# A change to a kernel

A Trainium2 kernel in Tile. Each change is traced through the code before it is run; then its result is given, and at the end why.

## The inputs

From the reference program:

~~~python
D_MODEL = 1024
BATCH = 1
SEQ = 256
DEPTH = 2
N_MIXERS = 2
GRID_W = 64
Q_BLOCK = 128
EPS = 1e-6
A_HEAD_DIM = 64
A_N_HEADS = D_MODEL // (2 * A_HEAD_DIM)
A_ROT = A_HEAD_DIM // 4
ROPE_THETA_1D = 500000.0
B_HEAD_DIM = 128
B_N_HEADS = D_MODEL // B_HEAD_DIM
B_N_KV = max(1, B_N_HEADS // 4)
B_GROUP = B_N_HEADS // B_N_KV
ROPE_THETA_AXIAL = 10000.0
D_FF = -(-8 * D_MODEL // (3 * 256)) * 256
N_A_LAYERS = (DEPTH + 1) // 2
N_B_LAYERS = DEPTH // 2
DEPTH_2 = 1
GMLP_WIDTH = 768
GMLP_GROUPS = 4
GMLP_GROUP_DIM = GMLP_WIDTH // GMLP_GROUPS
GMLP_CHUNK = 128
HEAD_DIM = 64
HEADS_PER_GROUP = 4
DILATED_GROUPS = ((128, 1), (512, 4), (2048, 16))
N_ATTN_GROUPS = 3
N_ATTN_HEADS = N_ATTN_GROUPS * HEADS_PER_GROUP
ATTN_WIDTH = N_ATTN_HEADS * HEAD_DIM
ATTN_OUT_WIDTH = HEADS_PER_GROUP * HEAD_DIM
ATTN_BLOCK = 128
ROPE_THETA = 500000.0
ROT_DIM = HEAD_DIM // 4
N_BRANCHES = 2
IN_WIDTH = 2 * GMLP_WIDTH + 3 * ATTN_WIDTH + N_BRANCHES * D_MODEL
D_FF_2 = 2816
def setup_inputs(seed=0):
    out = dict(first_inputs(seed))
    for name, value in second_inputs(seed + 1).items():
        if name != "x":
            out[name + "_2"] = value
    return out
def setup_inputs(seed=0):
    import zlib
    import numpy as np
    out = dict(_drawn_inputs(seed))
    spreads = {}
    factors = {'ada_b': 2.785,
     'norm1_g': 8.0,
     'norm2_g': 5.829,
     'a_lam_q1': 3.585,
     'a_lam_k1': 8.0,
     'a_lam_q2': 8.0,
     'a_subln_g': 8.0,
     'b_qnorm_g': 8.0,
     'b_knorm_g': 8.0,
     'mix_norm_g_2': 4.736,
     'gmlp_norm_g_2': 8.0,
     'ffn_norm_g_2': 10.926,
     'conv_b_2': 31.464,
     'final_norm_g_2': 8.064}
    for name, (base, spread) in spreads.items():
        noise = np.random.default_rng([zlib.crc32(name.encode()), seed]).standard_normal(out[name].shape)
        drawn = base * np.exp(spread * noise) if base else spread * noise
        out[name] = __import__('jax').numpy.asarray(drawn.astype(out[name].dtype))
    for name, factor in factors.items():
        out[name] = (out[name] * factor).astype(out[name].dtype)
    return out
~~~

## The kernel

This version passes the check below. Parts that the changes do not touch are left out, as marked.

~~~python
import math
from contextlib import ExitStack
import numpy as np
import concourse.bass as bass
import concourse.tile as tile
from concourse import mybir
from concourse._compat import with_exitstack
F32 = mybir.dt.float32
F32R = mybir.dt.float32r
I32 = mybir.dt.int32
AF = mybir.ActivationFunctionType
ALU = mybir.AluOpType
AX = mybir.AxisListType
PSUM = bass.MemoryType.PSUM
S = 256
UN = 1024
RB = 10
LIFT = 0
TM = 2
LAG = (2, 1, 1)
PACE0 = 1.0
RATE0 = 1.2
EXTRA = 7
HOLD = 4
SPLIT = 5
PRE = 4
D = 1024
KC = 8
FC = 22
EPS = 1e-6
EPS2 = EPS * EPS
PI_LO = float(np.nextafter(np.float32(math.pi), np.float32(0)))
NEG = -1e30
COLS = {}
# ... lines 35 to 42 left out
NCOL = _n
ROWS = {}
# ... lines 45 to 48 left out
NROW = _n
CONS = {}
# ... lines 51 to 54 left out
NCON = _n
class Stream:
    def __init__(self, tc, nc, units, whole, raw_p, hi_p, lo_p, rb, ahead):
        self.whole = whole
        self.tc, self.nc, self.units = tc, nc, units
        self.hold = []
        self.raw_p, self.hi_p, self.lo_p = raw_p, hi_p, lo_p
        self.rb, self.ahead = rb, ahead
        self.ndma = 0
        self.nconv = 0
        self.raw, self.hi, self.lo = {}, {}, {}
        self.cur = -1
    def dma(self, upto):
        while self.ndma <= min(upto, len(self.units) - 1):
            j = self.ndma
            ap = self.units[j]
            n = ap.shape[1]
            t = self.raw_p.tile([128, UN], F32, tag="raw", name="raw")
            self.last_dma = self.nc.sync.dma_start(out=t[:, :n], in_=ap)
            self.raw[j] = t
            self.ndma += 1
    def conv(self, upto, prefetch=True):
        while self.nconv <= min(upto, len(self.units) - 1):
# ... lines 78 to 85 left out
            hi = self.hi[j] = self.hi_p.tile([128, UN], F32R, tag="hi", name="hi")
            lo = self.lo[j] = self.lo_p.tile([128, UN], F32R, tag="lo", name="lo")
# ... lines 88 to 93 left out
    def behind(self):
        st = ExitStack()
        for i in self.hold:
            st.enter_context(self.tc.issue_after(i))
        return st
    def next_raw(self, ahead=None, prefetch=True):
        self.cur += 1
        self.conv(self.cur + (self.ahead if ahead is None else ahead), prefetch)
        return self.raw.pop(self.cur)
    def next(self, ahead=None):
        self.cur += 1
        self.conv(self.cur + (self.ahead if ahead is None else ahead))
        return self.hi.pop(self.cur), self.lo.pop(self.cur)
class Lane:
    def __init__(self, tc, width, lift=0):
        self.tc, self.width, self.lift = tc, width, lift
        self.pace, self.credit = 1.0, 0.0
        self.wait, self.act, self.done = [], [], set()
    def step(self, gen):
        with self.tc.high_priority(offset=min(self.lift, self.tc.cur_priority)) if self.lift else ExitStack():
            next(gen)
    def add(self, gen, deps=(), front=False):
        key = object()
        self.wait.insert(0 if front else len(self.wait), (key, gen, deps))
        return key
    def tick(self):
# ... lines 120 to 139 left out
    def busy(self):
        return bool(self.wait or self.act)
    def finish(self, keys):
        while not all(k in self.done for k in keys):
            self.tick()
@with_exitstack
def fused_blocks_kernel(ctx, tc, A, out):
    nc = tc.nc
    V, SC, T, G = nc.vector, nc.scalar, nc.tensor, nc.gpsimd
    uid = iter(range(1000))
    def pool(name, bufs=1, **kw):
        return ctx.enter_context(tc.tile_pool(name=name, bufs=bufs, **kw))
# ... lines 152 to 161 left out
    class Phase:
        def __init__(self):
            self.st = ExitStack()
            self.pools = {}
        def __enter__(self):
            return self
        def __exit__(self, *a):
            return self.st.__exit__(*a)
        def tile(self, shape, dt, tag, bufs=1):
            if tag not in self.pools:
                self.pools[tag] = self.st.enter_context(tc.tile_pool(name=f"ph_{tag}_{next(uid)}", bufs=bufs))
            return self.pools[tag].tile(shape, dt, tag=tag, name=tag)
    def mmb():
        return mm_p.tile([128, 512], F32, tag="mm", name="mm")
    def atb():
        return at_p.tile([128, 512], F32, tag="at", name="at")
    def scb():
        return sc_p.tile([128, 512], F32, tag="sc", name="sc")
    def f32(ap):
        return ap.bitcast(F32)
    units = []
    whole = set(range(2 * SPLIT))
    def add_units(name, part=None, first_whole=False):
        ap = A[name]
        if first_whole:
            whole.update((len(units), len(units) + 1))
        for i in part or range(ap.shape[0]):
            if ap.shape[2] <= UN:
                units.append(ap[i])
                continue
            o = 0
            for k in (8, 7, 7):
                units.append(ap[i, :, o:o + k * 128])
                o += k * 128
# ... lines 196 to 213 left out
    W = Stream(tc, nc, units, whole, raw_p, hi_p, lo_p, RB, 3)
    cb = cst.tile([128, D], F32, name="cb")
    nc.sync.dma_start(out=cb, in_=A["c"].broadcast_to([128, D]))
    cols = cst.tile([128, NCOL], F32, name="cols")
    SC.dma_start(out=cols, in_=A["cols"])
    x = per.tile([128, KC, S], F32, name="x")
    for i in range(0, KC, 4):
        nc.sync.dma_start(out=x[:, i:i + 4], in_=A["x"][:, i:i + 4])
    pos = cst.tile([128, 2], I32, name="pos")
    cons = cst.tile([128, NCON], F32, name="cons")
    rows = cst.tile([128, NROW], F32, name="rows")
    def late_inputs():
        nc.sync.dma_start(out=cons, in_=A["cons"])
        nc.sync.dma_start(out=rows, in_=A["rows"].broadcast_to([128, NROW]))
        nc.sync.dma_start(out=pos, in_=A["pos"])
    def col(name, i=0, n=None):
        o, w = COLS[name]
        return cols[:, o + i:o + (w if n is None else i + n)]
    def row(name):
        o, w = ROWS[name]
        return rows[:, o:o + w]
    def con(name):
        o, w = CONS[name]
        return cons[:, o:o + w]
    ident = con("ident")
    onesD = cst.tile([128, 128], F32, name="onesD")
    V.memset(onesD, 1.0 / D)
    epsc = cst.tile([128, 1], F32, name="epsc")
    V.memset(epsc, EPS)
    eps2c = cst.tile([128, 1], F32, name="eps2c")
    V.memset(eps2c, EPS2)
    epsD = cst.tile([128, 128], F32, name="epsD")
    V.memset(epsD, EPS / D)
    mod = [cst.tile([128, 48], F32, name=f"mod{i}") for i in range(2)]
    ada_raw = {}
    early = ctx.enter_context(ExitStack())
    ada_p = early.enter_context(tc.tile_pool(name="adap", bufs=6))
    def ada_dma(l, u):
        t = ada_p.tile([128, D], F32, tag="ada", name="ada")
        with tc.issue_after(W.last_dma.ins) if W.ndma else ExitStack():
            nc.sync.dma_start(out=t, in_=A[f"ada{l}"][u])
        ada_raw[l, u] = t
    def ada_dot(l, u):
        w = ada_raw.pop((l, u))
        with tc.issue_after(W.last_lo.ins) if hasattr(W, "last_lo") else ExitStack(), W.behind():
            V.tensor_tensor_reduce(
                out=w, in0=w, in1=cb, scale=1.0, scalar=0.0, op0=ALU.mult, op1=ALU.add,
                accum_out=mod[l][:, u:u + 1],
            )
    adab = [col("adab0"), col("adab1")]
    modv = [cst.tile([128, 48], F32, name=f"modv{i}") for i in range(2)]
    def pair(t, base):
        return t[:, base:base + 16].rearrange("p (k two) -> p k two", two=2)
    def mod_shift_scale(l, base, g, k0, n):
        m, b, v = pair(mod[l], base), pair(adab[l], base), pair(modv[l], base)
        ks = slice(k0, k0 + n)
        V.tensor_tensor(v[:, ks, :], m[:, ks, :], b[:, ks, :], op=ALU.add)
        V.scalar_tensor_tensor(v[:, ks, 1], v[:, ks, 1], 1.0, g[:, ks], op0=ALU.add, op1=ALU.mult)
    def mod_gate(l, base, n=8):
        V.tensor_tensor(modv[l][:, base:base + n], mod[l][:, base:base + n], adab[l][:, base:base + n], op=ALU.add)
    def scale_col(l, base, k):
        return modv[l][:, base + 2 * k + 1:base + 2 * k + 2]
    def shift_col(l, base, k):
        return modv[l][:, base + 2 * k:base + 2 * k + 1]
    def gate_col(l, base, c):
        return modv[l][:, base + c:base + c + 1]
    tab = {"load": None, "used": []}
    def table(name):
        with ExitStack() as st:
            for i in tab["used"]:
                st.enter_context(tc.issue_after(i))
            tab["load"] = SC.preload_act_table_set(name).ins
        tab["used"] = [tab["load"]]
    def lut(*a, **k):
        with tc.issue_after(tab["load"]):
            i = SC.activation(*a, **k)
        tab["used"].append(i.ins)
        return i
    LNEXP, SILU, GELU, EXPTANH = "natural_log_exp_and_others", "silu_and_others", "gelu_and_others", "exp_and_others"
    def mm3(o, sh, sl, mh, ml, start, stop):
        T.matmul(o, lhsT=sh, rhs=mh, start=start, stop=False)
        T.matmul(o, lhsT=sh, rhs=ml, start=False, stop=False)
        T.matmul(o, lhsT=sl, rhs=mh, start=False, stop=stop)
    def rsqrt_refine(y, neg_half_a, tmp, out_y):
        V.tensor_tensor(tmp, y, y, op=ALU.mult)
        V.tensor_tensor(tmp, tmp, neg_half_a, op=ALU.mult)
        return V.scalar_tensor_tensor(out_y, tmp, 1.5, y, op0=ALU.add, op1=ALU.mult)
    hh = per.tile([128, KC, S], F32R, name="hh")
    hl = per.tile([128, KC, S], F32R, name="hl")
    xs = per.tile([128, KC, S + 1], F32, name="xs")
    nst = {}
    def square_into(key, c, scale=None):
        if not nst["pe"] and c in (0, KC - 1):
            sq = nrm.tile([128, S], F32, tag="acc" + key, name="acc", bufs=2)
        else:
            sq = sq_p.tile([128, S], F32, tag="sq", name="sq")
# ... lines 310 to 324 left out
    def sum_sq(terms):
        ss = atb()[:, :S]
        ms = [(w, sq) for w, key in terms for sq in nst[key]]
        for n, (w, sq) in enumerate(ms):
            T.matmul(ss, lhsT=w, rhs=sq, start=n == 0, stop=n == len(ms) - 1)
        return ss
    def rstd_from(ss, bias=None, out_tag="rs_o"):
        y = nrm.tile([128, S], F32, tag="rs_y", name="rs_y")
        a = nrm.tile([128, S], F32, tag="rs_a", name="rs_a")
        tmp = nrm.tile([128, S], F32, tag="rs_t", name="rs_t")
        o = nrm.tile([128, S], F32, tag=out_tag, name="rs_o", bufs=2 if out_tag == "accf" else 1)
        lut(y, ss, AF.Ln, bias=bias or epsc)
        lut(y, y, AF.Exp, scale=-0.5)
        V.tensor_scalar(a, ss, -0.5, -0.5 * (EPS2 if bias is eps2c else EPS), op0=ALU.mult, op1=ALU.add)
        rsqrt_refine(y, a, tmp, o)
        return o
    def scale_chunk(c, scale, shift):
        if scale is not None:
            SC.activation(xs[:, c, :S], x[:, c, :], AF.Copy, scale=scale(c))
        if shift is not None:
            SC.copy(xs[:, c, S:], shift(c))
    def update_x(c, ps, gate, scale=None, shift=None):
        if gate is None:
            V.tensor_tensor(x[:, c, :], ps, x[:, c, :], op=ALU.add)
        else:
            V.scalar_tensor_tensor(x[:, c, :], ps, gate, x[:, c, :], op0=ALU.mult, op1=ALU.add)
        square_into("m", c)
        scale_chunk(c, scale, shift)
    def normed(r, shift):
        for c in range(KC):
            t = sq_p.tile([128, S], F32, tag="sq", name="sq")
            V.tensor_tensor(t, xs[:, c, :S], r, op=ALU.mult)
            if shift is None:
                i = SC.copy(hh[:, c, :], t)
                j = V.tensor_tensor(hl[:, c, :], t, f32(hh[:, c, :]), op=ALU.subtract)
            else:
                i = SC.activation(hh[:, c, :], t, AF.Identity, bias=shift(c))
                j = V.scalar_tensor_tensor(hl[:, c, :], t, shift(c), f32(hh[:, c, :]), op0=ALU.add, op1=ALU.subtract)
            if c == HOLD:
                W.hold = [i.ins, j.ins]
    def finish_norm(shift, first=None):
        ss = nst["ss"] if nst["pe"] else sum_sq([(onesD, "m")])
        nst["pe"] = False
        r = rstd_from(ss)
        o = first(shift) if first else None
        normed(r, shift)
        return r, o
    att = Lane(tc, 4, LIFT)
    ada = Lane(tc, 1)
    rate = [1.0, 0.0]
    def tick():
        att.tick()
        rate[1] += rate[0]
        while rate[1] >= 1.0:
            rate[1] -= 1.0
            ada.tick()
    need = {}
    def ada_job(l, us, after):
        def g():
            for i, u in enumerate(us):
                for v in us[i:i + 4]:
                    if (l, v) not in ada_raw:
                        ada_dma(l, v)
                ada_dot(l, u)
                yield
            after()
        return g()
    def evac_rope(ph, bank, cc, ss_):
        tm = ph.tile([128, 2, 4, 64], F32, "tm", TM)
        b = bank.rearrange("p (t n e) -> p t n e", t=2, n=4)
        SC.copy(tm[:, :, :, 16:], b[:, :, :, 16:])
        ra = ph.tile([128, 2, 4, 16], F32, "ra")
        rb = ph.tile([128, 2, 4, 16], F32, "rb")
        cb_ = cc.unsqueeze(2).to_broadcast([128, 2, 4, 16])
        s1 = ss_[:, :, 0:8].unsqueeze(2).to_broadcast([128, 2, 4, 8])
        s2 = ss_[:, :, 8:16].unsqueeze(2).to_broadcast([128, 2, 4, 8])
        V.tensor_tensor(ra, b[:, :, :, 0:16], cb_, op=ALU.mult)
        V.tensor_tensor(rb[:, :, :, 0:8], b[:, :, :, 8:16], s1, op=ALU.mult)
        V.tensor_tensor(rb[:, :, :, 8:16], b[:, :, :, 0:8], s2, op=ALU.mult)
        V.tensor_tensor(
            tm[:, :, :, 0:16].rearrange("p t n e -> p (t n) e"),
            ra.rearrange("p t n e -> p (t n) e"), rb.rearrange("p t n e -> p (t n) e"), op=ALU.add,
        )
        return tm.rearrange("p t n e -> p t (n e)")
    def split_bank(bank, n, hi, lo):
        SC.copy(hi, bank[:, :n])
        V.tensor_tensor(lo, bank[:, :n], f32(hi), op=ALU.subtract)
    def trans2f(ph, tm, tag, bufs=2):
        bk = atb()
        for j in range(2):
            for t in range(2):
                T.transpose(bk[:, j * 256 + t * 128:j * 256 + t * 128 + 128], tm[:, t, j * 128:(j + 1) * 128], ident)
        o = ph.tile([128, 2, 256], F32, tag, bufs)
        SC.copy(o.rearrange("p j q -> p (j q)"), bk)
        return o
    def trans_wf(ph, p):
        bk = atb()
        for kt in range(2):
            for qt in range(2):
                T.transpose(bk[:, kt * 256 + qt * 128:kt * 256 + qt * 128 + 128], p[:, qt, kt * 128:kt * 128 + 128], ident)
        o = ph.tile([128, 2, 256], F32, "wT", 2)
        SC.copy(o.rearrange("p j q -> p (j q)"), bk)
        return o
    ropea_c = con("ropea")[:, 0:32].rearrange("p (t e) -> p t e", t=2)
    ropea_s = con("ropea")[:, 32:64].rearrange("p (t e) -> p t e", t=2)
    def proj_tok(bank):
        for u in range(2):
            wh, wl = W.next()
            w_h = wh.rearrange("p (k n) -> p k n", k=4)
            w_l = wl.rearrange("p (k n) -> p k n", k=4)
            for t in range(2):
                ts_ = slice(t * 128, t * 128 + 128)
                for k in range(4):
                    kk = 4 * u + k
                    mm3(bank[:, t * 256:t * 256 + 256], hh[:, kk, ts_], hl[:, kk, ts_], w_h[:, k], w_l[:, k],
                        kk == 0 and t == 0, kk == KC - 1 and t == 1)
            tick()
    def proj_feat(o, wh, wl, k0, kn, mh, ml, first, last):
        for k in range(kn):
            ks = slice(k * 128, k * 128 + 128)
            mm3(o, wh[:, ks], wl[:, ks], mh[:, k0 + k], ml[:, k0 + k], first and k == 0, last and k == kn - 1)
    def out_proj(oh, ol, hk, preps, l, gbase):
        acc = None
        held = []
        for h in range(8):
            if acc is None:
                att.finish(preps)
                acc = [mmb() for _ in range(4)]
            att.finish([hk[h]])
            wh, wl = W.next(ahead=3 if h < 6 else 8 - h)
            if h < 6:
                for c in range(KC):
                    cs = slice(c * 128, c * 128 + 128)
                    mm3(acc[c // 2][:, (c % 2) * 256:(c % 2) * 256 + 256], wh[:, cs], wl[:, cs], oh[:, h], ol[:, h], h == 0 and c % 2 == 0, False)
                tick()
            else:
                held.append((wh, wl))
        ada.finish([need[f"g1{l}"], need[f"s2{l}"]])
        rate[0] = 0.0
        nst["pe"] = True
        for b in range(4):
            for c in (2 * b, 2 * b + 1):
                cs = slice(c * 128, c * 128 + 128)
                for j in range(2):
                    wh, wl = held[j]
                    mm3(acc[b][:, (c % 2) * 256:(c % 2) * 256 + 256], wh[:, cs], wl[:, cs], oh[:, 6 + j], ol[:, 6 + j], False, j == 1 and c % 2 == 1)
            for c in (2 * b, 2 * b + 1):
                update_x(c, acc[b][:, (c % 2) * 256:(c % 2) * 256 + 256], gate_col(l, gbase, c),
                         lambda c: scale_col(l, 24, c), lambda c: shift_col(l, 24, c))
    def ffn_in_first(shift):
        n = S if shift is None else S + 1
        bs = mmb(), mmb()
        for u in range(2):
            w = W.next_raw().rearrange("p (k s n) -> p k s n", k=4, s=2)
            for k in range(4):
                kk = 4 * u + k
                for s in range(2):
                    T.matmul(bs[s][:, :n], lhsT=w[:, k, s], rhs=xs[:, kk, :n], start=kk == 0, stop=kk == KC - 1)
        return bs
# ... lines 484 to 511 left out
    def swiglu(shift, upd, needs):
        r, bs = finish_norm(shift, ffn_in_first)
        table(SILU)
        with Phase() as ph:
            ffh = ph.tile([128, FC, S], F32R, "ffh")
            ffl = ph.tile([128, FC, S], F32R, "ffl")
            for f in range(FC):
                sg = ph.tile([128, S], F32, "sg", 2)
                pr = ph.tile([128, S], F32, "pr", 2)
                if f == 0:
                    sh = ph.tile([128, 2], F32, "sh")
                    for b, o, z in zip(bs, (sg, pr), (sh[:, 0:1], sh[:, 1:2])):
                        SC.copy(z, b[:, S:S + 1])
                        V.tensor_tensor(o, b[:, :S], r, op=ALU.mult)
                    lut(sg, sg, AF.Silu, bias=sh[:, 0:1])
                    V.scalar_tensor_tensor(pr, pr, sh[:, 1:2], sg, op0=ALU.add, op1=ALU.mult)
                else:
                    b = ffn_in()
                    lut(sg, b[:, :S], AF.Silu)
                    V.tensor_tensor(pr, b[:, S:], sg, op=ALU.mult)
                SC.copy(ffh[:, f], pr)
                V.tensor_tensor(ffl[:, f], pr, f32(ffh[:, f]), op=ALU.subtract)
                tick()
            ada.finish([need[n] for n in needs])
            table(LNEXP)
            ffn_out(ffh, ffl, upd)
    cc2 = cst.tile([128, 2, 16], F32, name="cc2")
    ss2 = cst.tile([128, 2, 16], F32, name="ss2")
    def rope_tables():
        rp = cst.tile([128, 2, 16], F32, name="rp")
        rn = cst.tile([128, 2, 16], F32, name="rn")
        rh = cst.tile([128, 2, 16], F32R, name="rh")
        rl = cst.tile([128, 2, 16], F32, name="rl")
        rm = cst.tile([128, 2, 16], F32, name="rm")
        posf = cst.tile([128, 2], F32, name="posf")
# ... lines 547 to 573 left out
        V.tensor_tensor(rm, rm, rp, op=ALU.max)
# ... lines 575 to 581 left out
    def start_dma(k):
        if k < KC:
            ada_dma(0, 2 * k)
            ada_dma(0, 2 * k + 1)
            W.dma(2 * k + 1)
            if 1 <= k <= EXTRA:
                ada_dma(0, 15 + k)
# ... lines 589 to 593 left out
    def layer0():
        ph = Phase()
        banks = [b() for b in (atb, mmb, mmb, scb) * 2]
        for k in range(KC):
# ... lines 598 to 607 left out
            V.scalar_tensor_tensor(h, x[:, k, :], sc, r0, op0=ALU.mult, op1=ALU.mult)
            SC.activation(hh[:, k, :], h, AF.Identity, bias=sh)
            V.tensor_scalar(h, h, sh, None, op0=ALU.add)
            V.tensor_tensor(hl[:, k, :], h, f32(hh[:, k, :]), op=ALU.subtract)
            for g in range(2):
                split = k >= SPLIT
                w = W.next(ahead=0) if split else W.next_raw(0, False)
                for t in range(2):
                    ts_ = slice(t * 128, t * 128 + 128)
                    for j in range(4):
                        o = banks[4 * g + j][:, t * 256:t * 256 + 256]
                        js = slice(j * 256, j * 256 + 256)
                        a, z = k == 0 and t == 0, k == KC - 1 and t == 1
                        if split:
                            mm3(o, hh[:, k, ts_], hl[:, k, ts_], w[0][:, js], w[1][:, js], a, z)
                        else:
                            T.matmul(o, lhsT=xs[:, k, ts_], rhs=w[:, js], start=a, stop=z)
        for u in range(16, 16 + RB):
# ... lines 626 to 628 left out
        lamt = cst.tile([128, 8], F32, name="lamt")
        lj = cst.tile([128, 64], F32, name="lj")
        lrow = row("lam").rearrange("p (f e) -> p f e", f=4)
        for i in range(2):
            V.tensor_tensor_reduce(
                out=lj, in0=lrow[:, 2 * i], in1=lrow[:, 2 * i + 1], scale=1.0, scalar=0.0,
                op0=ALU.mult, op1=ALU.add, accum_out=lamt[:, i:i + 1],
            )
        LAM0 = 0.8 - 0.6 * math.exp(0.0)
        gsub = cst.tile([128, 1], F32, name="gsub")
        V.tensor_scalar(gsub, col("subg"), 1.0 - LAM0, None, op0=ALU.mult)
        lut(lamt[:, 2:4], lamt[:, 0:2], AF.Exp)
        V.tensor_tensor(lamt[:, 4:5], lamt[:, 3:4], lamt[:, 2:3], op=ALU.subtract)
        V.tensor_scalar(lamt[:, 5:6], lamt[:, 4:5], -LAM0, None, op0=ALU.add)
        neglam = lamt[:, 5:6]
        oh = ph.tile([128, 8, S], F32R, "oh")
        ol = ph.tile([128, 8, S], F32R, "ol")
        grp = {}
        vts = {}
        def prep_a(g, q, k):
            qt = evac_rope(ph, q, ropea_c, ropea_s)
            kt = evac_rope(ph, k, ropea_c, ropea_s)
            yield
            grp[g] = trans2f(ph, qt, "qT", 4), trans2f(ph, kt, "kT", 4)
        def prep_v(g, v):
            vts[g] = xs[:, 2 * g:2 * g + 2, :S]
            SC.copy(vts[g], v.rearrange("p (t e) -> p t e", t=2))
        def head_a(h):
            g, j = divmod(h, 2)
            qT, kT = grp[g]
            bks = [scb(), scb()]
            for qt in range(2):
                qs = slice(qt * 128, qt * 128 + 128)
                for c in range(2):
                    rs_ = slice(64 * c, 64 * c + 64)
                    T.matmul(bks[c][:, qt * 256:qt * 256 + 256], lhsT=qT[rs_, j, qs], rhs=kT[rs_, j], start=qt == 0, stop=qt == 1)
            st = ph.tile([128, 24], F32, "st", 4)
            p = ph.tile([128, 4, 256], F32, "p", 3)
            for c in range(2):
                V.tensor_reduce(st[:, 2 * c:2 * c + 2], bks[c].rearrange("p (q k) -> p q k", q=2), axis=AX.X, op=ALU.max)
            V.tensor_scalar(st[:, 4:8], st[:, 0:4], -0.125, None, op0=ALU.mult)
            for c in range(2):
                for qt in range(2):
                    i = 2 * c + qt
                    lut(p[:, i], bks[c][:, qt * 256:qt * 256 + 256], AF.Exp, bias=st[:, 4 + i:5 + i], scale=0.125,
                        accum_out=st[:, 8 + i:9 + i])
            V.reciprocal(st[:, 12:14], st[:, 10:12])
            V.scalar_tensor_tensor(st[:, 12:14], st[:, 12:14], neglam, st[:, 8:10], op0=ALU.mult, op1=ALU.mult)
            for qt in range(2):
                V.scalar_tensor_tensor(p[:, qt], p[:, 2 + qt], st[:, 12 + qt:13 + qt], p[:, qt], op0=ALU.mult, op1=ALU.add)
            V.scalar_tensor_tensor(st[:, 14:16], st[:, 8:10], EPS, st[:, 8:10], op0=ALU.mult, op1=ALU.mult)
            for _ in range(LAG[0]):
                yield
            wT = trans_wf(ph, p)
            for _ in range(LAG[1]):
                yield
            while g not in vts:
                yield
            vt = vts[g]
            av = atb()[:, :256].rearrange("p (t e) -> p t e", t=2)
            for qt in range(2):
                for kt in range(2):
                    T.matmul(av[:, qt], lhsT=wT[:, kt, qt * 128:qt * 128 + 128], rhs=vt[:, kt, j * 128:j * 128 + 128],
                             start=qt == 0 and kt == 0, stop=qt == 1 and kt == 1)
            ao = ph.tile([128, 2, 128], F32, "ao", 2)
            for qt in range(2):
                SC.activation(ao[:, qt], av[:, qt], AF.Square, accum_out=st[:, 16 + qt:17 + qt])
            V.scalar_tensor_tensor(st[:, 16:18], st[:, 16:18], 1.0 / 128, st[:, 14:16], op0=ALU.mult, op1=ALU.add)
            lut(st[:, 18:20], st[:, 16:18], AF.Ln)
            lut(st[:, 18:20], st[:, 18:20], AF.Exp, scale=-0.5)
            V.tensor_scalar(st[:, 16:18], st[:, 16:18], -0.5, None, op0=ALU.mult)
            rsqrt_refine(st[:, 18:20], st[:, 16:18], st[:, 20:22], st[:, 22:24])
            for qt in range(2):
                SC.activation(ao[:, qt], av[:, qt], AF.Copy, scale=st[:, 22 + qt:23 + qt])
            for _ in range(LAG[2]):
                yield
            bk = atb()[:, :S]
            for qt in range(2):
                T.transpose(bk[:, qt * 128:qt * 128 + 128], ao[:, qt], ident)
            SC.activation(oh[:, h, :], bk, AF.Copy, scale=gsub)
            V.scalar_tensor_tensor(ol[:, h, :], bk, gsub, f32(oh[:, h, :]), op0=ALU.mult, op1=ALU.subtract)
        gk = {}
        hk = {}
# ... lines 712 to 719 left out
        att.tick()
        need["g10"] = ada.add(ada_job(0, list(range(16 + EXTRA, 24)), lambda: mod_gate(0, 16)))
        need["s20"] = ada.add(ada_job(0, list(range(24, 40)), lambda: mod_shift_scale(0, 24, col("n2g0"), 0, 8)))
        rate[0] = RATE0
        for g in range(4):
# ... lines 725 to 727 left out
        with ph:
            out_proj(oh, ol, hk, [], 0, 16)
        att.pace = 1.0
    layer0()
    need["g20"] = ada.add(ada_job(0, list(range(40, 48)), lambda: mod_gate(0, 40)))
    need["s11"] = ada.add(ada_job(1, list(range(0, 16)), lambda: mod_shift_scale(1, 0, col("n1g1"), 0, 8)))
    need["g11"] = ada.add(ada_job(1, list(range(16, 24)), lambda: mod_gate(1, 16)))
    need["s21"] = ada.add(ada_job(1, list(range(24, 40)), lambda: mod_shift_scale(1, 24, col("n2g1"), 0, 8)))
    need["g21"] = ada.add(ada_job(1, list(range(40, 48)), lambda: mod_gate(1, 40)))
    rate[0] = 0.72
    swiglu(lambda c: shift_col(0, 24, c), lambda c, b: update_x(c, b, gate_col(0, 40, c), lambda c: scale_col(1, 0, c)),
           ("g20", "s11"))
    finish_norm(lambda c: shift_col(1, 0, c))
    rb_c = con("ropeb")[:, 0:256].rearrange("p (t r e) -> p t r e", t=2, r=2)
    rb_s = con("ropeb")[:, 256:512].rearrange("p (t r e) -> p t r e", t=2, r=2)
    def layer1(ph):
        def norm_rope(bank, g):
            b = bank.rearrange("p (t n e) -> p t n e", t=2, n=2)
            tm = ph.tile([128, 2, 2, 128], F32, "tm", 2)
            st = ph.tile([128, 16], F32, "st2", 3)
            sqj = ph.tile([128, 128], F32, "sqj")
            for t in range(2):
                for n in range(2):
                    i = 2 * t + n
                    SC.activation(sqj, b[:, t, n], AF.Square, accum_out=st[:, i:i + 1])
            V.tensor_scalar(st[:, 4:8], st[:, 0:4], 1.0 / 128, EPS, op0=ALU.mult, op1=ALU.add)
            lut(st[:, 8:12], st[:, 4:8], AF.Ln)
            lut(st[:, 8:12], st[:, 8:12], AF.Exp, scale=-0.5)
            V.tensor_scalar(st[:, 4:8], st[:, 4:8], -0.5, None, op0=ALU.mult)
            rsqrt_refine(st[:, 8:12], st[:, 4:8], st[:, 12:16], st[:, 0:4])
            for t in range(2):
                for n in range(2):
                    i = 2 * t + n
                    V.scalar_tensor_tensor(tm[:, t, n], b[:, t, n], st[:, i:i + 1], g, op0=ALU.mult, op1=ALU.mult)
            ra = ph.tile([128, 2, 2, 64], F32, "ra")
            rb = ph.tile([128, 2, 2, 64], F32, "rb")
            for t in range(2):
                v = tm[:, t].rearrange("p n (r e) -> p n r e", r=2)
                cc = rb_c[:, t].unsqueeze(1).to_broadcast([128, 2, 2, 64])
                s1 = rb_s[:, t, :, 0:32].unsqueeze(1).to_broadcast([128, 2, 2, 32])
                s2 = rb_s[:, t, :, 32:64].unsqueeze(1).to_broadcast([128, 2, 2, 32])
                V.tensor_tensor(ra, v, cc, op=ALU.mult)
                V.tensor_tensor(rb[:, :, :, 0:32], v[:, :, :, 32:64], s1, op=ALU.mult)
                V.tensor_tensor(rb[:, :, :, 32:64], v[:, :, :, 0:32], s2, op=ALU.mult)
                V.tensor_tensor(v, ra, rb, op=ALU.add)
            return tm.rearrange("p t n e -> p t (n e)")
        kv = {}
        grp = {}
        def prep_k(bank):
            kt = norm_rope(bank, row("kng"))
            yield
            kv["k"] = trans2f(ph, kt, "k1", 1)
        def prep_v(bank):
            kv["v"] = ph.tile([128, 2, 256], F32, "v1")
            SC.copy(kv["v"].rearrange("p t e -> p (t e)"), bank)
            yield
        def prep_q(g, bank):
            qt = norm_rope(bank, row("qng"))
            yield
            grp[g] = trans2f(ph, qt, "qT", 4)
        BS = 128 ** -0.5
        oh1 = ph.tile([128, 8, S], F32R, "oh")
        ol1 = ph.tile([128, 8, S], F32R, "ol")
        def head_b(h):
            g, j = divmod(h, 2)
            qT, kT, vt = grp[g], kv["k"], kv["v"]
            n = h // 4
            bk = scb()
            p = ph.tile([128, 2, 256], F32, "p", 3)
            st = ph.tile([128, 8], F32, "st", 4)
            for qt in range(2):
                T.matmul(bk[:, qt * 256:qt * 256 + 256], lhsT=qT[:, j, qt * 128:qt * 128 + 128], rhs=kT[:, n],
                         start=qt == 0, stop=qt == 1)
            V.tensor_reduce(st[:, 0:2], bk.rearrange("p (c k) -> p c k", c=2), axis=AX.X, op=ALU.max)
            V.tensor_scalar(st[:, 2:4], st[:, 0:2], -BS, None, op0=ALU.mult)
            for qt in range(2):
                lut(
                    p[:, qt], bk[:, qt * 256:qt * 256 + 256], AF.Exp, bias=st[:, 2 + qt:3 + qt], scale=BS,
                    accum_out=st[:, 4 + qt:5 + qt],
                )
            V.reciprocal(st[:, 6:8], st[:, 4:6])
            for qt in range(2):
                V.tensor_scalar(p[:, qt], p[:, qt], st[:, 6 + qt:7 + qt], None, op0=ALU.mult)
            yield
            wT = trans_wf(ph, p)
            yield
            av = atb()[:, :S]
            for kt in range(2):
                T.matmul(av, lhsT=vt[:, kt, n * 128:n * 128 + 128], rhs=wT[:, kt], start=kt == 0, stop=kt == 1)
            SC.copy(oh1[:, h, :], av)
            V.tensor_tensor(ol1[:, h, :], av, f32(oh1[:, h, :]), op=ALU.subtract)
        hk = {}
        qk_ = []
# ... lines 821 to 826 left out
        for g in range(4):
            b = mmb()
            proj_tok(b)
            q = att.add(prep_q(g, b), front=True)
            qk_.append(q)
            for j in range(2):
                hk[2 * g + j] = att.add(head_b(2 * g + j), (q, *kk))
        out_proj(oh1, ol1, hk, qk_, 1, 16)
    with Phase() as ph1:
        layer1(ph1)
    ada.add(rope_tables())
    rate[0] = 0.72
    gfm = cst.tile([128, 8], F32, name="gfm")
    V.tensor_tensor(gfm, col("fing"), col("mixg"), op=ALU.mult)
    def upd_final(c, b):
        xc = x[:, c, :]
        V.scalar_tensor_tensor(xc, b, gate_col(1, 40, c), xc, op0=ALU.mult, op1=ALU.add)
        square_into("m", c)
        square_into("f", c, scale=col("fing", c, 1))
        scale_chunk(c, lambda c: gfm[:, c:c + 1], None)
    swiglu(lambda c: shift_col(1, 24, c), upd_final, ("g21",))
    while ada.busy():
        ada.tick()
    early.close()
    mix = [(onesD, "f"), (epsD, "m")]
    r12 = rstd_from(sum_sq(mix), eps2c)
    rcol = cst.tile([128, 2], F32, name="rcol")
    mcol = atb()[:, 0:2]
    ms = [(w, sq, t) for w, key in mix for sq in nst[key] for t in range(2)]
    for n, (w, sq, t) in enumerate(ms):
        T.matmul(mcol[:, t:t + 1], lhsT=sq[:, t * 128:t * 128 + 128], rhs=w[:, 0:1], start=n == 0, stop=n == len(ms) - 1)
    rct = cst.tile([128, 6], F32, name="rct")
    lut(rct[:, 0:2], mcol, AF.Ln, bias=eps2c)
    lut(rct[:, 0:2], rct[:, 0:2], AF.Exp, scale=-0.5)
    V.tensor_scalar(rct[:, 2:4], mcol, -0.5, -0.5 * EPS2, op0=ALU.mult, op1=ALU.add)
    rsqrt_refine(rct[:, 0:2], rct[:, 2:4], rct[:, 4:6], rcol)
# ... lines 863 to 875 left out
    yah = ph2.tile([128, 6, S], F32R, "yah")
    yal = ph2.tile([128, 6, S], F32R, "yal")
    v2h = ph2.tile([128, 2, 768], F32R, "v2h")
    v2l = ph2.tile([128, 2, 768], F32R, "v2l")
    ybh = ph2.tile([128, 2, S], F32R, "ybh")
    ybl = ph2.tile([128, 2, S], F32R, "ybl")
    with Phase() as ph:
        wsm = ph.tile([128, 4, 128], F32, "wsm")
        wsh = ph.tile([128, 4, 128], F32R, "wsh")
        wsl = ph.tile([128, 4, 128], F32R, "wsl")
        gmg = ph.tile([128, 768], F32, "gmg")
        G.dma_start(out=wsm, in_=A["wsp"])
        G.dma_start(out=gmg, in_=A["gmg"].broadcast_to([128, 768]))
# ... lines 889 to 892 left out
        V.tensor_tensor(wsl, wsm, f32(wsh), op=ALU.subtract)
        vz = ph.tile([128, 2, 768], F32, "vz")
        uz = ph.tile([128, 2, 768], F32, "uz")
        vnh = ph.tile([128, 2, 768], F32R, "vnh")
        vnl = ph.tile([128, 2, 768], F32R, "vnl")
# ... lines 898 to 907 left out
        def spatial():
            st = ph.tile([128, 16], F32, "st2")
            sj = ph.tile([128, 768], F32, "sj")
# ... lines 911 to 943 left out
        for i in range(3):
            b = mmb()
            proj_tok(b)
            bs3 = b.rearrange("p (t n) -> p t n", t=2)
            vs = slice(i * 256, i * 256 + 256)
            SC.copy(v2h[:, :, vs], bs3)
            V.tensor_tensor(v2l[:, :, vs], bs3, f32(v2h[:, :, vs]), op=ALU.subtract)
        att.finish([sp])
    def attention2(ph):
        qk2 = {}
        masks = ph.tile([128, 1152], F32, "masks")
        G.dma_start(out=masks, in_=A["masks"])
        mask0, mask1 = masks[:, 0:384], masks[:, 384:1152]
        def prep_c(p, g, bank):
            tm = evac_rope(ph, bank, cc2, ss2)
            yield
            bk = atb()
            for j in range(2):
                for t in range(2):
                    T.transpose(bk[:, j * 256 + t * 128:j * 256 + t * 128 + 128], tm[:, t, j * 128:(j + 1) * 128], ident)
            hi = ph.tile([128, 512], F32R, f"c{g}h")
            lo = ph.tile([128, 512], F32R, f"c{g}l")
            split_bank(bk, 512, hi, lo)
            qk2[p, g] = hi.rearrange("p (j q) -> p j q", j=2), lo.rearrange("p (j q) -> p j q", j=2)
        def slot_c(s):
            p, j = divmod(s, 2)
            rs_ = slice(64 * j, 64 * j + 64)
            st = ph.tile([128, 16], F32, "st2", 2)
            e0 = ph.tile([128, 384], F32, "e0")
            e1 = ph.tile([128, 768], F32, "e1")
            b0 = scb()
            for g in range(3):
                hi, lo = qk2[p, g]
                mm3(b0[:, g * 128:g * 128 + 256], hi[rs_, 0, 0:128], lo[rs_, 0, 0:128], hi[rs_, 1], lo[rs_, 1], True, True)
            V.tensor_tensor_reduce(out=e0, in0=b0[:, :384], in1=mask0, scale=1.0, scalar=-3e38, op0=ALU.add, op1=ALU.max,
                                   accum_out=st[:, 0:1])
            b1 = scb()
            b2 = scb()
            for g in range(3):
                hi, lo = qk2[p, g]
                o = b1[:, g * 256:g * 256 + 256] if g < 2 else b2[:, :256]
                mm3(o, hi[rs_, 0, 128:256], lo[rs_, 0, 128:256], hi[rs_, 1], lo[rs_, 1], True, True)
            V.tensor_tensor_reduce(out=e1[:, :512], in0=b1, in1=mask1[:, :512], scale=1.0, scalar=-3e38, op0=ALU.add,
                                   op1=ALU.max, accum_out=st[:, 1:2])
            V.tensor_tensor_reduce(out=e1[:, 512:], in0=b2[:, :256], in1=mask1[:, 512:], scale=1.0, scalar=-3e38,
                                   op0=ALU.add, op1=ALU.max, accum_out=st[:, 2:3])
            V.tensor_tensor(st[:, 1:2], st[:, 1:2], st[:, 2:3], op=ALU.max)
            V.tensor_scalar(st[:, 2:4], st[:, 0:2], -0.125, None, op0=ALU.mult)
            lut(e0, e0, AF.Exp, bias=st[:, 2:3], scale=0.125, accum_out=st[:, 4:5])
            lut(e1, e1, AF.Exp, bias=st[:, 3:4], scale=0.125, accum_out=st[:, 5:6])
            V.reciprocal(st[:, 6:8], st[:, 4:6])
            V.tensor_scalar(e0, e0, st[:, 6:7], None, op0=ALU.mult)
            V.tensor_scalar(e1, e1, st[:, 7:8], None, op0=ALU.mult)
            yield
            for g in range(3):
                hi = ph.tile([128, 2, S], F32R, "wzh", 2)
                lo = ph.tile([128, 2, S], F32R, "wzl", 2)
                G.memset(f32(hi[:, 1, 0:128]), 0.0)
                G.memset(f32(lo[:, 1, 0:128]), 0.0)
                bk = atb()
                T.transpose(bk[:, 0:128], e0[:, g * 128:g * 128 + 128], ident)
                T.transpose(bk[:, 128:256], e1[:, g * 256:g * 256 + 128], ident)
                T.transpose(bk[:, 256:384], e1[:, g * 256 + 128:g * 256 + 256], ident)
                if g == 2:
                    att.done.add(("slot", s))
                SC.copy(hi[:, 0, :], bk[:, 0:256])
                SC.copy(hi[:, 1, 128:], bk[:, 256:384])
                V.tensor_tensor(lo[:, 0, :], bk[:, 0:256], f32(hi[:, 0, :]), op=ALU.subtract)
                V.tensor_tensor(lo[:, 1, 128:], bk[:, 256:384], f32(hi[:, 1, 128:]), op=ALU.subtract)
                yield
                if g == 0:
                    av = atb()[:64, :S]
                hd = g * 4 + s
                vs = slice(hd * 64, hd * 64 + 64)
                for kt in range(2):
                    a, z = g == 0 and kt == 0, g == 2 and kt == 1
                    T.matmul(av, lhsT=v2h[:, kt, vs], rhs=hi[:, kt], start=a, stop=False)
                    T.matmul(av, lhsT=v2h[:, kt, vs], rhs=lo[:, kt], start=False, stop=False)
                    T.matmul(av, lhsT=v2l[:, kt, vs], rhs=hi[:, kt], start=False, stop=z)
            SC.copy(ybh[rs_, p, :], av)
            V.tensor_tensor(ybl[rs_, p, :], av, f32(ybh[rs_, p, :]), op=ALU.subtract)
        att.done.add(("slot", -1))
        gts = ph.tile([128, 16, S], F32, "gts")
        prev = ()
        for p in range(2):
            kk = []
            for g in range(3):
                b = mmb()
                proj_tok(b)
                kk.append(att.add(prep_c(p, g, b), prev, front=True))
            prev = tuple(att.add(slot_c(s), (*kk, ("slot", s - 1))) for s in (2 * p, 2 * p + 1))
            for u in range(4 * p, 4 * p + 4):
                b = mmb()
                for s in range(2):
                    wh, wl = W.next()
                    proj_feat(b[:, s * 256:s * 256 + 256], wh, wl, 0, 8, hh, hl, True, True)
                    tick()
                lut(gts[:, 2 * u:2 * u + 2].rearrange("p a b -> p (a b)"), b, AF.Tanh, scale=0.5)
        while att.busy():
            att.tick()
        for c in range(KC):
            wh, wl = W.next()
            b = mmb()
            proj_feat(b[:, :256], wh, wl, 0, 6, yah, yal, True, True)
            proj_feat(b[:, 256:], wh[:, 768:], wl[:, 768:], 0, 2, ybh, ybl, True, True)
            mab = ph.tile([128, 2, S], F32, "tm", 2)
            ma, mb = mab[:, 0], mab[:, 1]
            V.scalar_tensor_tensor(ma, gts[:, c], 1.0, b[:, :256], op0=ALU.add, op1=ALU.mult)
            V.scalar_tensor_tensor(mb, gts[:, 8 + c], 1.0, b[:, 256:], op0=ALU.add, op1=ALU.mult)
            V.tensor_tensor(ma, ma, mb, op=ALU.add)
            SC.activation(hh[:, c], ma, AF.Copy, scale=0.5)
            V.scalar_tensor_tensor(hl[:, c], ma, 0.5, f32(hh[:, c]), op0=ALU.mult, op1=ALU.subtract)
            tick()
    with ph2:
# ... lines 1058 to 1060 left out
    for c in range(KC):
        wh, wl = W.next()
        b = atb()[:, :S]
        proj_feat(b, wh, wl, 0, 8, hh, hl, True, True)
        update_x(c, b, None, lambda c: col("ffng", c, 1))
        tick()
    rf, bf = finish_norm(None, ffn_in_first)
    with Phase() as ph:
        ffh = ph.tile([128, FC, S], F32R, "ffh")
        ffl = ph.tile([128, FC, S], F32R, "ffl")
        table(GELU)
        for f in range(FC):
            cv = ph.tile([128, S], F32, "sg", 2)
            pr = ph.tile([128, S], F32, "pr", 2)
            if f == 0:
                b = ph.tile([128, 2 * S], F32, "bf")
# ... lines 1077 to 1101 left out
    ada = f(i["ada_w"])
# ... lines 1103 to 1137 left out
    def kcols(w, starts):
        v = w.reshape(2, 4, 128, -1)
        u = np.stack([v[:, :, :, s:s + 256].transpose(0, 2, 1, 3) for s in starts])
        return f(u.reshape(2 * len(starts), 128, 1024))
# ... lines 1142 to 1147 left out
    def gate_up(w):
        v = w.reshape(2, 4, 128, 2, FC, 128)
        return f(v.transpose(4, 0, 2, 1, 3, 5).reshape(2 * FC, 128, 1024))
    def chunks(w):
        k = w.shape[0] // 128
        return f(w.reshape(k, 128, 8, 128).transpose(2, 1, 0, 3).reshape(8, 128, k * 128))
# ... lines 1154 to 1161 left out
    qk = np.stack([wq, wk], axis=3).transpose(0, 2, 1, 3, 4).reshape(D, 1536)
# ... lines 1163 to 1172 left out
def _masks():
    q, k = np.arange(S)[:, None], np.arange(S)[None, :]
    dist = q - k
    m = []
    for window, dil in ((128, 1), (512, 4), (2048, 16)):
        ok = (dist >= 0) & (dist % dil == 0) & (dist // dil <= window // dil)
        m.append(np.where(ok, 0.0, NEG))
    m0 = np.concatenate([a[:128, :128] for a in m], axis=1)
    m1 = np.concatenate([a[128:] for a in m], axis=1)
    return np.ascontiguousarray(np.concatenate([m0, m1], axis=1).astype(np.float32))
def _consts():
    c = {}
    c["ident"] = np.eye(128, dtype=np.float32)
    t = np.arange(S, dtype=np.float32)
    def angles(pos, half, theta):
        fr = np.float32(theta) ** (-np.arange(half, dtype=np.float32) / np.float32(half))
        a = (pos[:, None] * fr[None, :].astype(np.float32)).astype(np.float32).astype(np.float64)
        co, si = np.cos(a), np.sin(a)
        return np.concatenate([co, co], 1), np.concatenate([-si, si], 1)
# ... lines 1192 to 1201 left out
def kernel(**inputs):
# ... lines 1203 to 1207 left out
    aps = {
        n: nc.dram_tensor(f"in_{n}", a.shape, mybir.dt.from_np(a.dtype), kind="ExternalInput").ap()
        for n, a in arrays.items()
    }
    o = nc.dram_tensor("out_0", (128, KC, S), F32, kind="ExternalOutput").ap()
# ... lines 1213 to 1218 left out
~~~

## The check

Each version is built for the chip and then run in the instruction-level simulator with its race detector on. The run must end, and the outputs must be finite and agree with the reference within bounds. A version can fail by a data race, a semaphore race, a deadlock, NaN or inf, wrong values, a read of memory that it has not written, or a refusal by the build. The simulator fills memory that was never written with NaN and refuses most reads of bytes that still belong to an earlier tile. Tile gives a tile its slot at its first write; tiles of one tag take their slots in the order in which the code first writes them, while other ready work may be reordered; a deadlock over slots is found when the kernel is built.

## Change 1, to the kernel above

~~~diff
--- before.py
+++ after.py
@@ -409,13 +409,16 @@
     def split_bank(bank, n, hi, lo):
         SC.copy(hi, bank[:, :n])
         V.tensor_tensor(lo, bank[:, :n], f32(hi), op=ALU.subtract)
-    def trans2f(ph, tm, tag, bufs=2):
+    def trans2f(ph, tm, tag, bufs=2, scale=None):
         bk = atb()
         for j in range(2):
             for t in range(2):
                 T.transpose(bk[:, j * 256 + t * 128:j * 256 + t * 128 + 128], tm[:, t, j * 128:(j + 1) * 128], ident)
         o = ph.tile([128, 2, 256], F32, tag, bufs)
-        SC.copy(o.rearrange("p j q -> p (j q)"), bk)
+        if scale is None:
+            SC.copy(o.rearrange("p j q -> p (j q)"), bk)
+        else:
+            SC.activation(o.rearrange("p j q -> p (j q)"), bk, AF.Copy, scale=scale)
         return o
     def trans_wf(ph, p):
         bk = atb()
@@ -649,7 +652,7 @@
             qt = evac_rope(ph, q, ropea_c, ropea_s)
             kt = evac_rope(ph, k, ropea_c, ropea_s)
             yield
-            grp[g] = trans2f(ph, qt, "qT", 4), trans2f(ph, kt, "kT", 4)
+            grp[g] = trans2f(ph, qt, "qT", 4, 0.125), trans2f(ph, kt, "kT", 4)
         def prep_v(g, v):
             vts[g] = xs[:, 2 * g:2 * g + 2, :S]
             SC.copy(vts[g], v.rearrange("p (t e) -> p t e", t=2))
@@ -665,12 +668,12 @@
             st = ph.tile([128, 24], F32, "st", 4)
             p = ph.tile([128, 4, 256], F32, "p", 3)
             for c in range(2):
-                V.tensor_reduce(st[:, 2 * c:2 * c + 2], bks[c].rearrange("p (q k) -> p q k", q=2), axis=AX.X, op=ALU.max)
-            V.tensor_scalar(st[:, 4:8], st[:, 0:4], -0.125, None, op0=ALU.mult)
+                V.tensor_reduce(st[:, 2 * c:2 * c + 2], bks[c].rearrange("p (q k) -> p q k", q=2), axis=AX.X, op=ALU.max,
+                                negate=True)
             for c in range(2):
                 for qt in range(2):
                     i = 2 * c + qt
-                    lut(p[:, i], bks[c][:, qt * 256:qt * 256 + 256], AF.Exp, bias=st[:, 4 + i:5 + i], scale=0.125,
+                    lut(p[:, i], bks[c][:, qt * 256:qt * 256 + 256], AF.Exp, bias=st[:, i:i + 1],
                         accum_out=st[:, 8 + i:9 + i])
             V.reciprocal(st[:, 12:14], st[:, 10:12])
             V.scalar_tensor_tensor(st[:, 12:14], st[:, 12:14], neglam, st[:, 8:10], op0=ALU.mult, op1=ALU.mult)
@@ -734,14 +737,29 @@
     need["g11"] = ada.add(ada_job(1, list(range(16, 24)), lambda: mod_gate(1, 16)))
     need["s21"] = ada.add(ada_job(1, list(range(24, 40)), lambda: mod_shift_scale(1, 24, col("n2g1"), 0, 8)))
     need["g21"] = ada.add(ada_job(1, list(range(40, 48)), lambda: mod_gate(1, 40)))
+    ropeb = {"k": con("ropeb"), "q": early.enter_context(tc.tile_pool(name="ropeq", bufs=1)).tile([128, 512], F32, name="ropeq")}
+    def gain_tables():
+        for n in "qk":
+            g = row(n + "ng").rearrange("p (r e) -> p r e", r=2)
+            for t in range(2):
+                for half, o in enumerate((0, 256)):
+                    src = con("ropeb")[:, o + t * 128:o + t * 128 + 128].rearrange("p (r e) -> p r e", r=2)
+                    dst = ropeb[n][:, o + t * 128:o + t * 128 + 128].rearrange("p (r e) -> p r e", r=2)
+                    if half == 0:
+                        V.tensor_tensor(dst, src, g, op=ALU.mult)
+                    else:
+                        V.tensor_tensor(dst[:, :, 0:32], src[:, :, 0:32], g[:, :, 32:64], op=ALU.mult)
+                        V.tensor_tensor(dst[:, :, 32:64], src[:, :, 32:64], g[:, :, 0:32], op=ALU.mult)
+                yield
+    ada.add(gain_tables())
     rate[0] = 0.72
     swiglu(lambda c: shift_col(0, 24, c), lambda c, b: update_x(c, b, gate_col(0, 40, c), lambda c: scale_col(1, 0, c)),
            ("g20", "s11"))
     finish_norm(lambda c: shift_col(1, 0, c))
-    rb_c = con("ropeb")[:, 0:256].rearrange("p (t r e) -> p t r e", t=2, r=2)
-    rb_s = con("ropeb")[:, 256:512].rearrange("p (t r e) -> p t r e", t=2, r=2)
     def layer1(ph):
-        def norm_rope(bank, g):
+        def norm_rope(bank, n):
+            rb_c = ropeb[n][:, 0:256].rearrange("p (t r e) -> p t r e", t=2, r=2)
+            rb_s = ropeb[n][:, 256:512].rearrange("p (t r e) -> p t r e", t=2, r=2)
             b = bank.rearrange("p (t n e) -> p t n e", t=2, n=2)
             tm = ph.tile([128, 2, 2, 128], F32, "tm", 2)
             st = ph.tile([128, 16], F32, "st2", 3)
@@ -758,7 +776,7 @@
             for t in range(2):
                 for n in range(2):
                     i = 2 * t + n
-                    V.scalar_tensor_tensor(tm[:, t, n], b[:, t, n], st[:, i:i + 1], g, op0=ALU.mult, op1=ALU.mult)
+                    SC.activation(tm[:, t, n], b[:, t, n], AF.Copy, scale=st[:, i:i + 1])
             ra = ph.tile([128, 2, 2, 64], F32, "ra")
             rb = ph.tile([128, 2, 2, 64], F32, "rb")
             for t in range(2):
@@ -774,7 +792,7 @@
         kv = {}
         grp = {}
         def prep_k(bank):
-            kt = norm_rope(bank, row("kng"))
+            kt = norm_rope(bank, "k")
             yield
             kv["k"] = trans2f(ph, kt, "k1", 1)
         def prep_v(bank):
@@ -782,7 +800,7 @@
             SC.copy(kv["v"].rearrange("p t e -> p (t e)"), bank)
             yield
         def prep_q(g, bank):
-            qt = norm_rope(bank, row("qng"))
+            qt = norm_rope(bank, "q")
             yield
             grp[g] = trans2f(ph, qt, "qT", 4)
         BS = 128 ** -0.5
@@ -807,7 +825,7 @@
                 )
             V.reciprocal(st[:, 6:8], st[:, 4:6])
             for qt in range(2):
-                V.tensor_scalar(p[:, qt], p[:, qt], st[:, 6 + qt:7 + qt], None, op0=ALU.mult)
+                SC.activation(p[:, qt], p[:, qt], AF.Copy, scale=st[:, 6 + qt:7 + qt])
             yield
             wT = trans_wf(ph, p)
             yield
~~~

### Trace

1. Hunks in order.
 - `trans2f` gains `scale=None`; with a scale the evacuation is `SC.activation(..., AF.Copy, scale=scale)` from an `at` bank into `o`.
 - `prep_a` passes 0.125 for the `qT` tile (4 bufs).
 - `head_a`: the max reduction gets `negate=True`, the `tensor_scalar` into `st[:, 4:8]` goes, and the Exp takes bias `st[:, i:i + 1]` with no scale.
 - Top level: a dict `ropeb` with "k" = `con("ropeb")` in place and "q" = a new [128, 512] tile in a pool entered on `early`; `gain_tables()` is added to lane `ada`.
 - `rb_c`, `rb_s` move into `norm_rope(bank, n)`; the gain multiply becomes a ScalarE copy with scale.
 - `prep_k`, `prep_q` pass "k", "q".
 - `head_b` normalises `p` on ScalarE in place.

2. `trans2f` with scale. The source `bk` is PSUM, the output SBUF F32, the scale an immediate. The Trainium skill on ScalarE gives `out = func(scale * in + bias)` with immediate or [128,1] scales, and ScalarE may read PSUM. Multiplying by 0.125 is an exact power of two, so `qT` holds q/8. The `k1` and layer-1 `qT` callers leave `scale` None. Legal and right.

3. `head_a` softmax. Does the bias still match? Before: exp(0.125·s − 0.125·max s). After: the scores are s/8 and `st[:, 0:4]` holds −max of s/8, if `negate=True` negates the reduced value. For c=0, i=0,1 uses `st[:, 0:2]`; for c=1, i=2,3 uses `st[:, 2:4]`; the reductions write `st[:, 0:2]` and `st[:, 2:4]`. Columns 4:8 have no later reader in the printed lines of `head_a`: the next reads are 8:12, 12:14, 14:16, 16:24. Sums still land in 8:12. The values agree.

4. `ropeb["q"]` pool lifetime. `early` holds `adap`; the new pool is entered after `layer0()` has left its `ph`. The swiglu and layer-1 phases open later and close earlier. `early.close()` comes after the second `swiglu`, and `norm_rope` runs only inside `layer1`. No use after release. Growth is 2 KiB per partition; the total cannot be formed from the printed lines.

5. Gain algebra. Old: v = x·r·g, then `ra = v*cc`, `rb[0:32] = v[32:64]*s1`, `rb[32:64] = v[0:32]*s2`. New: v = x·r, so cc must carry g, s1 must carry g[32:64], s2 must carry g[0:32]. `dst[:, :, 0:32] = src[:, :, 0:32]*g[:, :, 32:64]` and its partner do that. Offsets: o + t·128 with o = 0 and 256, t = 0, 1 covers 0:512, matching "(t r e)" with e=64. For "qk", q is done first from the raw table, then k overwrites the table element by element. The final contents are right.

6. The name `n` in `norm_rope`. The loops `for n in range(2)` rebind it. Are `ropeb[n]` lookups affected? Both stand on the first two lines, before any loop, so they see "k" or "q". Closed by that placement.

7. Who runs `gain_tables` before `norm_rope` reads? It is a generator, so nothing is emitted at `ada.add(gain_tables())`. The lane is `ada = Lane(tc, 1)`, width 1, and `add` appends at `len(self.wait)`. Jobs ahead, in order: g20 with 8 dots, s11 with 16, g11 with 8, s21 with 16, g21 with 8. That is 56 steps before the first gain step, and four gain steps follow. The returned key is discarded; it is not put in `need`.

8. Forced progress before layer 1. Layer 0's `out_proj` finished g10 and s20 earlier. `swiglu` calls `ada.finish([need[n] for n in needs])` with needs ("g20", "s11"): this forces 8+16 = 24 steps, not 56. `finish_norm(lambda c: shift_col(1, 0, c))` contains no ada call. Inside layer 1 the only printed force is in `out_proj`: `ada.finish([need[f"g1{l}"], need[f"s2{l}"]])`, i.e. 48 steps, and it stands after `att.finish(preps)` at h=0, where `preps` is `qk_`. All `norm_rope` calls for q have been emitted by then. Even that force leaves g21 and the gain tables behind.

9. Voluntary progress. `rate[0] = 0.72` gives 0.72 ada steps per `tick()`. The printed swiglu loop ticks once per f: 22 ticks, 15.84 steps, raised to 24 by the finish. `ffn_in` and `ffn_out` are left out, so their ticks are unseen. If `ffn_out` ticks once per unit (8 chunks in three pieces = 24 units), about 17 more steps, near 41. Each `proj_tok` gives 2 ticks; k, v and the first q project for about 6 ticks, 4 steps: near 45. The last q adds about 4 more. All are below 56. The four gain steps therefore would not have been emitted; only with many unseen ticks in `ffn_in` would 60 be reached, and nothing printed guarantees it.

10. What the reads then meet. `prep_k` calls `norm_rope(bank, "k")`, which reads the raw `con("ropeb")`: written by `late_inputs`, but without the k gain, so wrong but finite. `prep_q` calls `norm_rope(bank, "q")`, where `V.tensor_tensor(ra, v, cc, op=ALU.mult)` reads `ropeb["q"]`. Its only writers are the gain `V.tensor_tensor(dst, ...)` lines, emitted later in program order. Tile tracks dependencies in traced order, so a later write is no producer for this read. The tile has not had its first write, hence no slot or contents: a read of memory never written. The later gain writes, during the second `swiglu`, help nobody.

11. `head_b` and the ScalarE copies. `SC.activation(p[:, qt], p[:, qt], AF.Copy, scale=st[:, 6 + qt:7 + qt])` uses a [128,1] SBUF scale written by `V.reciprocal`; Tile supplies that wait. In place is same-address, element for element. `tm[:, t, n]` from the PSUM bank is the same form as the existing `ao` scaling. Legal.

12. Weighing. The arithmetic and operand forms hold. The weak point is the ordering of `gain_tables`: last in a width-1 FIFO lane, with its key dropped and no `finish` before layer 1. The k table read early would give wrong values only at the output comparison; the q tile read is met earlier, as an unwritten tile. The unseen ticks of `ffn_in`, `ffn_out` and `Lane.tick` leave some doubt. The forecast is a read of never-written memory at the first `prep_q`.

Verdict before the run: it reads memory that it has not written, or goes out of bounds (chance of passing: 17 in 100).

### Result

The version read memory that it had not written, or went out of bounds.

~~~text
RuntimeError: Attempt to read data for sbuf tensor ropeq_1740 (id: 241) accessed memory that's potentially conflicting with
  - oh_601 (line 173, id: 105)
~~~

## Trying a fix

Steps 7 to 10 found it: ropeq_1740 (id 241) is the unwritten `ropeb["q"]`; its bytes still hold oh_601 (line 173, id 105), layer 0's `oh`. The gain steps must be emitted before layer 1, so they go first in the lane and `swiglu` awaits their key.

~~~diff
--- before.py
+++ after.py
@@ -752,8 +752,8 @@
                         V.tensor_tensor(dst[:, :, 32:64], src[:, :, 32:64], g[:, :, 0:32], op=ALU.mult)
                 yield
-    ada.add(gain_tables())
+    need["gain"] = ada.add(gain_tables(), front=True)
     rate[0] = 0.72
     swiglu(lambda c: shift_col(0, 24, c), lambda c, b: update_x(c, b, gate_col(0, 40, c), lambda c: scale_col(1, 0, c)),
-           ("g20", "s11"))
+           ("g20", "s11", "gain"))
     finish_norm(lambda c: shift_col(1, 0, c))
     def layer1(ph):
~~~

`front=True` puts the four gain steps ahead of the 56 dot steps, and the key in `needs` makes the first `swiglu` emit them all before `ffn_out`, so both tables are traced as written before `norm_rope`. The pool already fitted in the failing build. Risks are a left-out later reader of raw `ropeb`, the unseen `Lane.tick`, and a fault in layer 1 that the early stop hid. These look small. Chance of passing: 88 in 100.

The patched version passed the check.

The run confirms that the order of emission was the fault; the patched version was not run on a chip. The patch cures it: all four gain steps are now traced before layer 1. With `front=True`, waiting for "g20" and "s11" in `swiglu` likely already covers the gain steps, so the "gain" key is a guard, not proven alone. The change is kept whole; the 56 dot steps now only queue behind the four gain steps.

## Why change 1 failed

Tile takes dependencies in traced order, so a write emitted after a read is no producer for it. It records each instruction's dependencies as the code issues it, from the accesses already made to the tile. Before the change, `norm_rope` took its gain from `row("qng")` or `row("kng")` and its angles from `con("ropeb")`, all loaded by `late_inputs`, so no lane step stood between the tables and their reader.

A chip would be harmed too: q would be multiplied by leftover bytes, and the in-place k table would lack its gain, by the code's order (not run).

The trace in hindsight. Step 7 found the dropped key and the queue of 56 steps; step 8 with the forced 24, and step 10, decided the case. Step 9 rested on the left-out `Lane.tick`, `ffn_in` and `ffn_out`; the first result settles that their ticks did not bring all of the q gain table's writes before the read. It does not show how many steps were run. The second fault named, the k table used without its gain, never showed in a run of its own; the patched version cures it by the same order, since the generator fills both tables.

To carry over. When a change moves writes into a generator on a queued lane, count the steps queued ahead and check that the writes are emitted before the first reader in every case, by a forced finish or by enough counted ticks.
